# A change to a kernel

A Trainium2 kernel in Tile for eight cores. Each change is traced through the code before it is run; then its result is given, and at the end why.

## The inputs

From the reference program:

~~~python
D_MODEL = 1024
BATCH = 1
SEQ = 512
DEPTH = 2
N_MIXERS = 2
N_A_LAYERS = (DEPTH + 1) // 2
N_B_LAYERS = DEPTH // 2
SSM_GROUP = 16
SSM_GROUPS = D_MODEL // SSM_GROUP
SSM_STATE = 64
N_DIR = 2
DT_MIN = 1e-3
DT_MAX = 1e-1
CONV_WIDTH = 3
MEM_LEN = 256
XATTN_HEADS = 4
XATTN_HEAD_DIM = D_MODEL // XATTN_HEADS
D_FF = 4 * D_MODEL
EPS = 1e-6
kernel_name = "hybrid_s5_shortconv_encoder"
~~~

The reference program's inputs, by name, type and shape, before any split over the cores:

~~~text
x: bfloat16 [1, 512, 1024]
mem: bfloat16 [1, 256, 1024]
norm_mix: bfloat16 [2, 1024]
norm_xattn: bfloat16 [2, 1024]
norm_mem: bfloat16 [2, 1024]
norm_ffn: bfloat16 [2, 1024]
norm_final: bfloat16 [1024]
a_w_in: bfloat16 [1, 1024, 1024]
a_lambda_re: bfloat16 [1, 2, 64, 64]
a_lambda_im: bfloat16 [1, 2, 64, 64]
a_log_dt: bfloat16 [1, 2, 64]
a_b_re: bfloat16 [1, 2, 64, 64, 16]
a_b_im: bfloat16 [1, 2, 64, 64, 16]
a_c_re: bfloat16 [1, 2, 64, 16, 64]
a_c_im: bfloat16 [1, 2, 64, 16, 64]
a_d: bfloat16 [1, 64, 16]
a_w_glu: bfloat16 [1, 1024, 1024]
a_w_out: bfloat16 [1, 1024, 1024]
b_w_in: bfloat16 [1, 1024, 3072]
b_conv_w: bfloat16 [1, 3, 1024]
b_w_out: bfloat16 [1, 1024, 1024]
x_w_q: bfloat16 [2, 1024, 1024]
x_w_kv: bfloat16 [2, 1024, 2048]
x_w_o: bfloat16 [2, 1024, 1024]
f_w1: bfloat16 [2, 1024, 4096]
f_w2: bfloat16 [2, 4096, 1024]
~~~

## The kernel

This version passes the check below. Parts that the changes do not touch are left out, as marked.

~~~python
import math
from concourse import mybir
from concourse import masks
F32, BF16, F16 = mybir.dt.float32, mybir.dt.bfloat16, mybir.dt.float16
AF = mybir.ActivationFunctionType
OP = mybir.AluOpType
AX = mybir.AxisListType
ALL = ("core_a", "core_b", "hbm")
GROUPS = [list(range(8))]
EPS = 1e-6
MAGIC = 12582912.0
TWO_PI = 6.283185
HALF = 256
# ... lines 14 to 27 left out
def kernel(tc, ins, outs):
# ... lines 29 to 34 left out
    with ExitStack() as st:
        cst = st.enter_context(tc.sbuf_pool(name="cst", bufs=1))
        wp = st.enter_context(tc.sbuf_pool(name="wp", bufs=1))
        wk = st.enter_context(tc.sbuf_pool(name="wk", bufs=2))
        ex = st.enter_context(tc.sbuf_pool(name="ex", bufs=2))
        pp = st.enter_context(tc.psum_pool(name="pp", bufs=4))
        s5_scope = tc.sbuf_pool(name="s5", bufs=1)
        s5 = s5_scope.__enter__()
        def mm(shape=None, dt=F32):
            return pp.tile(shape or [128, 512], dt, name="mm", tag="mm", bufs=4)
        def mk(shape=None, dt=F32):
            return pp.tile(shape or [128, 512], dt, name="mk", tag="mk", bufs=1)
        def tr(shape, dt):
            return pp.tile(shape, dt, name="tr", tag="tr", bufs=2)
        def sm(shape, dt=F32):
            return pp.tile(shape, dt, name="sm", tag="sm", bufs=1)
        dma = nc.sync.dma_start
        V, S, G, T = nc.vector, nc.scalar, nc.gpsimd, nc.tensor
        gate = []
        def later(inst):
            for g in gate:
                tc.add_manual_dep(inst.ins, g.ins.name, mybir.DependencyInfo(
# ... lines 57 to 64 left out
        PRE = S.preload_act_table_set
        PRE("natural_log_exp_and_others")
        xs = s5.tile([128, 4, 128], BF16, name="xs")
        gt = cst.tile([128, 128], BF16, name="gt")
        gt2 = cst.tile([128, 128], BF16, name="gt2")
        ldt = cst.tile([128, 2], BF16, name="ldt")
# ... lines 71 to 79 left out
        br = s5.tile([128, 8, 16], BF16, name="br")
        bi = s5.tile([128, 8, 16], BF16, name="bi")
        cr0 = s5.tile([128, 2, 64], BF16, name="cr0")
        ci0 = s5.tile([128, 2, 64], BF16, name="ci0")
# ... lines 84 to 95 left out
        mem = cst.tile([128, 2, 1024], BF16, name="mem")
        w_k, w_v, w_q, w_o, w_1, w_2 = [], [], [], [], [], []
# ... lines 98 to 100 left out
        def load_layer(i):
            w_q.append(wload(f"w_q{i}", ins["x_w_q"][i], 256))
            w_o.append(wload(f"w_o{i}", ins["x_w_o"][i], 128))
            w_1.append(wload(f"w_1{i}", ins["f_w1"][i], 512, 2))
            w_2.append(wload(f"w_2{i}", ins["f_w2"][i], 1024, 2))
        idf = cst.tile([128, 128], F32, name="idf")
        masks.make_identity(nc, idf[:])
        idb = cst.tile([128, 128], BF16, name="idb")
        V.tensor_copy(idb[:], idf[:])
        idh = cst.tile([128, 128], F16, name="idh")
        V.tensor_copy(idh[:], idf[:])
        oneb = cst.tile([128, 1], BF16, name="oneb")
        V.memset(oneb[:], 1.0)
        epst = cst.tile([128, 1], F32, name="epst")
        V.memset(epst[:], EPS)
        halfpi = cst.tile([128, 1], F32, name="halfpi")
        V.memset(halfpi[:], math.pi / 2)
        E = s5.tile([128, 18], F32, name="E")
        io = dict(channel_multiplier=0, allow_small_or_imprecise_dtypes=True)
        G.iota(E[0:64, 0:8], [[-1, 8]], base=7, **io)
        G.iota(E[64:128, 0:8], [[1, 8]], base=0, **io)
        G.iota(E[0:64, 8:16], [[1, 8]], base=1, **io)
        G.iota(E[64:128, 8:16], [[-1, 8]], base=8, **io)
        G.iota(E[:, 16:18], [[7, 2]], base=1, **io)
        K64 = s5.tile([128, 64], F32, name="K64")
        G.iota(K64[:], [[1, 64]], base=0, **io)
        Z = s5.tile([128, 8, 240], F16, name="Z")
        V.memset(Z[:], 0.0)
        V.tensor_copy(Z[:, :, 112:128], idh[:].rearrange("p (g h) -> p g h", g=8))
        sent = []
        def allgather(stream, src, dst, pattern):
            with tc.collective(replica_groups=GROUPS, shared_outs=[dst], sems=1, stream=stream) as cc:
                (recv,) = cc.sems
                inc = cc.remote_dma_broadcast_einops(dst, src, remote_sem=recv, repeat=pattern)
                sent.append(cc.last_trigger)
                cc.wait_inc(recv, inc, acquire=[dst])
        def alltoall(stream, src, dst, pattern):
            with tc.collective(replica_groups=GROUPS, shared_outs=[dst], sems=1, stream=stream) as cc:
                (recv,) = cc.sems
                inc = cc.remote_dma_broadcast_einops(dst, src, remote_sem=recv, rearrange=pattern)
                sent.append(cc.last_trigger)
                cc.wait_inc(recv, inc, acquire=[dst])
        def partial_ss(h, nb):
            sq = wk.tile([128, nb * 128], BF16, name="sq", tag="sq")
            S.activation(sq[:], h, AF.Square)
            ps = sm([128, nb])
            for b in range(nb):
                T.matmul(ps[:, b:b + 1], sq[:, b * 128:(b + 1) * 128], oneb[:], start=True, stop=True)
            return ps
        def send_norm(half, h, g):
            pay = ex.tile([128, HALF // 2 + 2], F32, name=f"pay{half}", tag=f"pay{half}")
            S.activation(pay[:, 0:HALF // 2].bitcast(F16), h, AF.Copy, scale=g)
            ps = partial_ss(h, 2)
            V.tensor_copy(pay[:, HALF // 2:], ps[:])
            ev = ex.tile([128, 8, HALF // 2 + 2], F32, name=f"ev{half}", tag=f"ev{half}", bufs=1)
            allgather(f"s{half}", pay[:], ev[:], "R p f -> S p R f")
            return ev
        def stats(ssv, nb, power):
            t = wk.tile([128, nb], F32, name="sst", tag="sst", bufs=4)
            V.tensor_reduce(t[:], ssv.rearrange("p r b -> p b r"), axis=AX.X, op=OP.add)
            r = wk.tile([128, nb], F32, name="rst", tag="rst", bufs=4)
            S.activation(r[:], t[:], AF.Ln, scale=1.0 / 1024, bias=epst[:])
            S.activation(r[:], r[:], AF.Exp, scale=power)
            return r
        def rows(r, nb, name, ps=None):
            ps = tr([128, nb, 128], F32) if ps is None else ps
            for b in range(nb):
                T.transpose(ps[:, b, :], r[:, b:b + 1].to_broadcast([128, 128]), idf[:])
            t = wk.tile([128, nb * 128], F32, name=name, tag=name)
            S.activation(t[:], ps[:].rearrange("p b t -> p (b t)"), AF.Copy)
            return t
# ... lines 172 to 190 stand in the diff
        xsq = wk.tile([128, 128], BF16, name="xsq", tag="xsq")
        for c in range(2):
            pay = ex.tile([128, HALF // 2 + 2], F32, name=f"pay{c}", tag=f"pay{c}")
            for b in range(2):
                S.activation(xsq[:], xs[:, 2 * c + b, :], AF.Square, accum_out=pay[:, HALF // 2 + b:HALF // 2 + b + 1])
            evx.append(pay)
        for c in range(2):
            pay = evx[c]
            S.activation(pay[:, 0:HALF // 2].bitcast(F16), xps[:, 2 * c:2 * c + 2, :].rearrange("p b t -> p (b t)"), AF.Copy, scale=g_mix[0])
# ... lines 200 to 207 stand in the diff
        w_glu = wload("w_glu", ins["a_w_glu"][0], 128)
        w_out = wload("w_out", ins["a_w_out"][0], 128)
        load_layer(0)
        b_in = wp.tile([128, 3, 8, 128], BF16, name="b_in")
        for s_ in range(3):
            later(dma(out=b_in[:, s_], in_=ins["b_w_in"][0][:, bass.ds(pid * 128 + s_ * 1024, 128)].rearrange("(k p) n -> p k n", p=128)))
        b_out = wload("b_out", ins["b_w_out"][0], 128)
# ... lines 215 to 346 stand in the diff
            ps = mm([128, 8, 128], F16)
            for g in range(8):
# ... lines 349 to 354 stand in the diff
            for g in range(8):
# ... lines 356 to 372 stand in the diff
                g = g2 * 2 + gg
                for r, o, js in ((0, 128, slice(0, 7)), (1, 0, slice(1, 8))):
                    for n, ct in enumerate((Cr, nCi)):
                        T.matmul(ps[:, gg, o:o + 112], BZ[:, r, n, g, :], ct[:, g, js, :].rearrange("p j h -> p (j h)"),
                                 start=(n == 0), stop=(n == 1))
# ... lines 378 to 416 stand in the diff
            for gg in range(4):
                g = g4 * 4 + gg
                T.matmul(ps[:, gg, :], U[:, g, :], M[:, g, :], start=True, stop=False)
                for s_, c_ in ((sr, Cr), (si, nCi)):
                    T.matmul(ps[:, gg, :], s_[:, g, :], c_[:, g].rearrange("p j h -> p (j h)"), start=False, stop=(s_ is si))
            S.activation(zT[:, :, g4 * 4:(g4 + 1) * 4, :].rearrange("k j g h -> k g j h"), ps[:].rearrange("k g (j h) -> k g j h", j=8), AF.Gelu_apprx_tanh)
# ... lines 423 to 429 stand in the diff
            V.tensor_copy(t[:].rearrange("p (k j) -> p j k", j=8), zps[:, :, c * 32:(c + 1) * 32])
            z.append(t)
# ... lines 432 to 483 stand in the diff
            ps = partial_ss(h[c][:], 2)
            V.tensor_copy(pay[:, :, 64:65], ps[:].unsqueeze(2))
            rep = e2.tile([128, 4, 2, 65], F32, name=f"qr{c}", tag=f"qr{c}", bufs=1)
            V.tensor_copy(rep[:].rearrange("p a e t -> p a (e t)"), pay[:].rearrange("p e t -> p (e t)").unsqueeze(1).to_broadcast([128, 4, 130]))
# ... lines 488 to 496 stand in the diff
                    for k in range(8):
                        T.matmul(ps[:, d, :], w_q[i][:, k, d * 128:(d + 1) * 128], qe[c][:, k, 0:64].bitcast(F16), start=(k == 0), stop=(k == 7))
                qh = wk.tile([128, 2, 128], F16, name="qh", tag="qh")
# ... lines 500 to 511 stand in the diff
                    for d in range(2):
                        T.matmul(ps[:, 0:256], a_[:, d, :], b_[:, d, :], start=(n == 0), stop=(n == 5))
                        n += 1
# ... lines 515 to 538 stand in the diff
                allgather(f"s{c}", o[:].rearrange("p d t -> p (d t)"), e[:].rearrange("p r d t -> p r (d t)"), "R p f -> S p R f")
                out_.append(e)
            return out_
        def xattn_out(i, c, e):
            ps = mm([128, 2, 128])
# ... lines 544 to 558 stand in the diff
                for f in range(2):
                    ft = f2_ * 2 + f
                    for m in range(4):
                        T.matmul(ps[:, f, :], w_2[i][:, m, ft * 128:(ft + 1) * 128], a[:, m, :], start=(m == 0), stop=(m == 3))
                if f2_ % 2:
                    V.tensor_copy(part[:, 2 * f2_:2 * f2_ + 2, :], ps[:])
                else:
# ... lines 566 to 614 stand in the diff
            gcc = wk.tile([128, HALF], F32, name="gcc", tag="gcc")
            V.tensor_tensor(gcc[:], pss[2][:, 0:HALF], rw[1][:], op=OP.mult)
            gcs.append(gcc)
        ecv = []
        for c in range(2):
            o = c * HALF
            ps = mm()
            for t_ in range(3):
                T.matmul(ps[:, 0:HALF], dgw[:, t_, :], zc[:, o + t_:o + t_ + HALF], start=(t_ == 0), stop=(t_ == 2))
            zp = ex.tile([128, HALF], F16, name=f"zp{c}", tag=f"pl{c}")
            V.tensor_tensor(zp[:], ps[:, 0:HALF], gcs[c][:], op=OP.mult)
# ... lines 626 to 640 stand in the diff
            pt = tr([128, 2, 128], F16)
            for b in range(2):
                T.transpose(pt[:, b, :], hg[:, b * 128:(b + 1) * 128], idh[:])
            pay = ex.tile([128, HALF // 2 + 2], F32, name=f"pay{c}", tag=f"pay{c}")
            V.tensor_copy(pay[:, 0:HALF // 2].bitcast(F16), pt[:].rearrange("p b f -> p (b f)"))
            V.tensor_copy(pay[:, HALF // 2:], ps[:])
            ev = ex.tile([128, 8, HALF // 2 + 2], F32, name=f"ev{c}", tag=f"ev{c}", bufs=1)
            allgather(f"s{c}", pay[:], ev[:], "R p f -> S p R f")
            r = stats(ev[:, :, HALF // 2:], 2, -0.5)
            ott = e2.tile([128, 2, 8, 128], BF16, name=f"pt{c}", tag=f"pt{c}", bufs=1)
            for b in range(2):
                ot = ott[:, b]
# ... lines 653 to 655 stand in the diff
~~~

## The check

Each version is built for the chip and then run in the instruction-level simulator with its race detector on. The run must end, and the outputs must be finite and agree with the reference within bounds. A version can fail by a data race, a semaphore race, a deadlock, NaN or inf, wrong values, a read of memory that it has not written, or a refusal by the build. The simulator fills memory that was never written with NaN and refuses most reads of bytes that still belong to an earlier tile. Tile gives a tile its slot at its first write; tiles of one tag take their slots in the order in which the code first writes them, while other ready work may be reordered; a deadlock over slots is found when the kernel is built.

## Change 1, to the kernel above

~~~diff
--- before.py
+++ after.py
@@ -172,19 +172,20 @@
         def gathered(ps, w, rhs, n=8, col=slice(0, 128)):
             for k in range(n):
                 T.matmul(ps, w[:, k, col], rhs(k), start=(k == 0), stop=(k == n - 1))
+        ET = mybir.EngineType
+        order = tc.manual_schedule(engines={ET.PE, ET.Activation, ET.DVE})
+        order.__enter__()
         def gains(src, name, alloc=None):
             gps = (alloc or tr)([128, 128], BF16)
             T.transpose(gps[:], src[:], idb[:])
             t = cst.tile([128, 128], F32, name=name)
             V.tensor_copy(t[:], gps[:])
             return t
-        act_order = tc.manual_schedule(engines={mybir.EngineType.Activation})
-        act_order.__enter__()
-        V.tensor_copy(gt[64:72, :].rearrange("g (r p) -> g r p", r=2), ldt[64:72, :].unsqueeze(2).to_broadcast([8, 2, 64]))
-        gc0 = gains(gt, "gc0")
         xps = tr([128, 4, 128], BF16)
         for b in range(4):
             T.transpose(xps[:, b, :], xs[:, b, :], idb[:])
+        V.tensor_copy(gt[64:72, :].rearrange("g (r p) -> g r p", r=2), ldt[64:72, :].unsqueeze(2).to_broadcast([8, 2, 64]))
+        gc0 = gains(gt, "gc0")
         h = [cst.tile([128, HALF], F32, name=f"h{c}") for c in range(2)]
         g_mix = [gc0[:, 32:33], gc0[:, 33:34]]
         evx = []
@@ -200,8 +201,6 @@
             ev = ex.tile([128, 8, HALF // 2 + 2], F32, name=f"ev{c}", tag=f"ev{c}", bufs=1)
             allgather(f"s{c}", pay[:], ev[:], "R p f -> S p R f")
             evx[c] = ev
-        for c in range(2):
-            V.tensor_copy(h[c][:], xps[:, 2 * c:2 * c + 2, :].rearrange("p b t -> p (b t)"))
         gate[:] = sent[-2:]
         later(dma(out=mem[:], in_=ins["mem"][0].rearrange("(b p) f -> p b f", p=128)))
         load_kv(0)
@@ -215,132 +214,133 @@
         load_kv(1)
         lre, lim = gc0[:, 0:8], gc0[:, 8:16]
         sc = lambda n, w: s5.tile([128, 8, w], F32, name=n)
+        s8 = lambda n: s5.tile([128, 8], F32, name=n)
         dt = s5.tile([128, 8], F32, name="dt")
         S.activation(dt[:], gc0[:, 64:72], AF.Exp)
+        for c in range(2):
+            S.activation(h[c][:], xps[:, 2 * c:2 * c + 2, :].rearrange("p b t -> p (b t)"), AF.Copy)
+        den, tmp8, qre, qim, am1 = s8("den"), s8("tmp8"), s8("qre"), s8("qim"), s8("am1")
+        V.tensor_tensor(den[:], lre, lre, op=OP.mult)
+        V.tensor_tensor(tmp8[:], lim, lim, op=OP.mult)
+        V.tensor_tensor(den[:], den[:], tmp8[:], op=OP.add)
+        V.reciprocal(den[:], den[:])
         alp = s5.tile([128, 8], F32, name="alp")
-        V.tensor_tensor(alp[:], lre, dt[:], op=OP.mult)
         tau = s5.tile([128, 8], F32, name="tau")
         V.scalar_tensor_tensor(tau[:], lim, 1.0 / (2 * math.pi), dt[:], op0=OP.mult, op1=OP.mult)
+        V.tensor_tensor(alp[:], lre, dt[:], op=OP.mult)
         Eb = E[:].unsqueeze(1).to_broadcast([128, 8, 18])
         mag = sc("mag", 18)
-        V.tensor_tensor(mag[:], Eb, alp[:].unsqueeze(2).to_broadcast([128, 8, 18]), op=OP.mult)
-        S.activation(mag[:], mag[:], AF.Exp)
         ang = s5.tile([128, 8, 18], F32, name="ang")
         rnd = s5.tile([128, 8, 18], F32, name="rnd")
         V.tensor_tensor(ang[:], Eb, tau[:].unsqueeze(2).to_broadcast([128, 8, 18]), op=OP.mult)
+        V.tensor_tensor(mag[:], Eb, alp[:].unsqueeze(2).to_broadcast([128, 8, 18]), op=OP.mult)
         V.tensor_scalar(rnd[:], ang[:], MAGIC, MAGIC, op0=OP.add, op1=OP.subtract)
         V.tensor_tensor(ang[:], ang[:], rnd[:], op=OP.subtract)
+        S.activation(mag[:], mag[:], AF.Exp)
+        cps = tr([128, 2, 128], BF16)
+        T.transpose(cps[:, 0, :], cr0[:].rearrange("q r p -> q (r p)"), idb[:])
+        T.transpose(cps[:, 1, :], ci0[:].rearrange("q r p -> q (r p)"), idb[:])
+        Cre = s5.tile([128, 8, 16], F16, name="Cre")
+        nCim = s5.tile([128, 8, 16], F16, name="nCim")
+        PRE("trig_and_small")
+        sinp, cosp = sc("sinp", 18), sc("cosp", 18)
+        S.activation(sinp[:], ang[:], AF.Sin, scale=TWO_PI)
+        aang = s5.tile([128, 8, 18], F32, name="aang")
+        S.activation(aang[:], ang[:], AF.Abs)
+        S.activation(cosp[:], aang[:], AF.Sin, scale=-TWO_PI, bias=halfpi[:])
         rot = s5.tile([128, 8, 64], F32, name="rot")
         rrd = s5.tile([128, 8, 64], F32, name="rrd")
         V.tensor_tensor(rot[:], K64[:].unsqueeze(1).to_broadcast([128, 8, 64]), ang[:, :, 17:18].to_broadcast([128, 8, 64]), op=OP.mult)
         V.tensor_scalar(rrd[:], rot[:], MAGIC, MAGIC, op0=OP.add, op1=OP.subtract)
         V.tensor_tensor(rot[:], rot[:], rrd[:], op=OP.subtract)
-        cps = tr([128, 2, 128], BF16)
-        T.transpose(cps[:, 0, :], cr0[:].rearrange("q r p -> q (r p)"), idb[:])
-        T.transpose(cps[:, 1, :], ci0[:].rearrange("q r p -> q (r p)"), idb[:])
-        Cre = s5.tile([128, 8, 16], F16, name="Cre")
-        nCim = s5.tile([128, 8, 16], F16, name="nCim")
-        S.activation(Cre[:], cps[:, 0, :].rearrange("q (g h) -> q g h", g=8), AF.Copy)
-        S.activation(nCim[:], cps[:, 1, :].rearrange("q (g h) -> q g h", g=8), AF.Copy, scale=-1.0)
-        sinp, cosp = sc("sinp", 18), sc("cosp", 18)
-        PRE("trig_and_small")
-        S.activation(sinp[:], ang[:], AF.Sin, scale=TWO_PI)
-        aang = s5.tile([128, 8, 18], F32, name="aang")
-        S.activation(aang[:], ang[:], AF.Abs)
-        S.activation(cosp[:], aang[:], AF.Sin, scale=-TWO_PI, bias=halfpi[:])
         sinr = s5.tile([128, 8, 64], F16, name="sinr")
         cosr = s5.tile([128, 8, 64], F16, name="cosr")
         S.activation(sinr[:], rot[:], AF.Sin, scale=TWO_PI)
-        S.activation(rot[:], rot[:], AF.Abs)
-        S.activation(cosr[:], rot[:], AF.Sin, scale=-TWO_PI, bias=halfpi[:])
+        arot = rrd
+        S.activation(arot[:], rot[:], AF.Abs)
+        S.activation(cosr[:], arot[:], AF.Sin, scale=-TWO_PI, bias=halfpi[:])
         PRE("natural_log_exp_and_others")
+        S.activation(Cre[:], cps[:, 0, :].rearrange("q (g h) -> q g h", g=8), AF.Copy)
+        S.activation(nCim[:], cps[:, 1, :].rearrange("q (g h) -> q g h", g=8), AF.Copy, scale=-1.0)
         are, aim = [s5.tile([128, 8, 16], F16, name=n) for n in ("are", "aim")]
         ar1, ai1 = s5.tile([128, 8], F32, name="ar1"), s5.tile([128, 8], F32, name="ai1")
+        V.tensor_tensor(ai1[:], mag[:, :, 16], sinp[:, :, 16], op=OP.mult)
+        V.tensor_tensor(aim[:], mag[:, :, 0:16], sinp[:, :, 0:16], op=OP.mult)
         V.tensor_tensor(ar1[:], mag[:, :, 16], cosp[:, :, 16], op=OP.mult)
-        V.tensor_tensor(ai1[:], mag[:, :, 16], sinp[:, :, 16], op=OP.mult)
         V.tensor_tensor(are[:], mag[:, :, 0:16], cosp[:, :, 0:16], op=OP.mult)
-        V.tensor_tensor(aim[:], mag[:, :, 0:16], sinp[:, :, 0:16], op=OP.mult)
+        a1i = ai1[:]
+        V.tensor_scalar(am1[:], ar1[:], -1.0, None, op0=OP.add)
+        t8 = s8("t8")
+        V.tensor_tensor(tmp8[:], a1i, lim, op=OP.mult)
+        V.tensor_tensor(qre[:], am1[:], lre, op=OP.mult)
+        V.tensor_tensor(qim[:], a1i, lre, op=OP.mult)
+        V.tensor_tensor(t8[:], am1[:], lim, op=OP.mult)
+        V.tensor_tensor(qre[:], qre[:], tmp8[:], op=OP.add)
+        V.tensor_tensor(qim[:], qim[:], t8[:], op=OP.subtract)
+        V.tensor_tensor(qre[:], qre[:], den[:], op=OP.mult)
+        V.tensor_tensor(qim[:], qim[:], den[:], op=OP.mult)
+        def cmul(eng, o_re, o_im, xr, xi, yr, yi, shape, tag, neg=False, mid=None):
+            t = []
+            for n in range(2):
+                big = s5.tile([128, 2, 5 if len(shape) == 4 else 8] + shape[2:], F16, name=f"{tag}{n}", tag=f"{tag}{n}", bufs=1)[:, :, 0:shape[1]]
+                t += [big[:, 0], big[:, 1]]
+            eng.tensor_tensor(t[0], xr, yr, op=OP.mult)
+            eng.tensor_tensor(t[1], xi, yi, op=OP.mult)
+            eng.tensor_tensor(o_re, t[0], t[1], op=OP.add if neg else OP.subtract)
+            if mid:
+                mid()
+            eng.tensor_tensor(t[2], xr, yi, op=OP.mult)
+            eng.tensor_tensor(t[3], xi, yr, op=OP.mult)
+            eng.tensor_tensor(o_im, t[2], t[3], op=OP.subtract if neg else OP.add)
+        Bre = s5.tile([128, 8, 16], F16, name="Bre")
+        Bim = s5.tile([128, 8, 16], F16, name="Bim")
+        q3 = lambda t: t[:].unsqueeze(2).to_broadcast([128, 8, 16])
+        cmul(V, Bre[:], Bim[:], q3(qre), q3(qim), br[:], bi[:], [128, 8, 16], "rq")
+        gc = gains(gt2, "gc", mk)
+        rs = [stats(evx[c][:, :, HALF // 2:], 2, -0.5) for c in range(2)]
         dec = s5.tile([128, 8, 64], F32, name="dec")
-        V.tensor_copy(dec[:], mag[:, :, 17:18].to_broadcast([128, 8, 64]))
-        V.memset(dec[:, :, 0:1], 0.0)
-        rx = []
-        for c in range(2):
-            r = stats(evx[c][:, :, HALF // 2:], 2, -0.5)
-            rx.append(rows(r, 2, "rb"))
-        usb = s5.tile([128, 8, 64], F16, name="usb")
+        G.tensor_copy(dec[:], mag[:, :, 17:18].to_broadcast([128, 8, 64]))
+        G.memset(dec[:, :, 0:1], 0.0)
+        psu = []
         for c in range(2):
             ps = mm()
             gathered(ps[:, 0:HALF], w_in, lambda k: evx[c][:, k, 0:HALF // 2].bitcast(F16))
-            V.tensor_tensor(usb[:, :, c * 32:(c + 1) * 32].rearrange("p j k -> p k j"),
-                            ps[:, 0:HALF].rearrange("p (k j) -> p k j", j=8),
-                            rx[c][:].rearrange("p (k j) -> p k j", j=8), op=OP.mult)
+            psu.append(ps)
+        rx = [rows(rs[c], 2, "rb") for c in range(2)]
+        usb = s5.tile([128, 8, 64], F16, name="usb")
+        def put_u():
+            for c in range(2):
+                V.tensor_tensor(usb[:, :, c * 32:(c + 1) * 32].rearrange("p j k -> p k j"),
+                                psu[c][:, 0:HALF].rearrange("p (k j) -> p k j", j=8),
+                                rx[c][:].rearrange("p (k j) -> p k j", j=8), op=OP.mult)
+        sh4 = [128, 8, 8, 16]
+        pw = lambda t, o, gs: t[:, :, o:o + 8].unsqueeze(3).to_broadcast(sh4)[:, gs]
+        vec = lambda t, gs: t[:].unsqueeze(2).to_broadcast(sh4)[:, gs]
+        WTre = s5.tile(sh4, F16, name="WTre")
+        WTim = s5.tile(sh4, F16, name="WTim")
+        Cr = s5.tile(sh4, F16, name="Cr")
+        nCi = s5.tile(sh4, F16, name="nCi")
+        for eng, tag, gs in ((G, "pt", slice(5, 8)), (V, "rv", slice(0, 5))):
+            cmul(eng, WTre[:, gs], WTim[:, gs], pw(are, 0, gs), pw(aim, 0, gs), vec(Bre, gs), vec(Bim, gs),
+                 [128, gs.stop - gs.start, 8, 16], tag, mid=put_u if eng is V else None)
         psU = mm([128, 8, 64])
         for g in range(8):
             for j in range(8):
                 T.matmul(psU[:, g, :], Z[:, g, (7 - j) * 16:(7 - j) * 16 + 128], usb[:, j, :], start=(j == 0), stop=(j == 7))
         U = s5.tile([128, 8, 64], F16, name="U")
         V.tensor_copy(U[:], psU[:])
-        def memory_stats():
-            mss = cst.tile([128, 2], F32, name="mss")
-            msq = wk.tile([128, 1024], BF16, name="msq", tag="mh", bufs=1)
-            for b in range(2):
-                S.activation(msq[:], mem[:, b, :], AF.Square, accum_out=mss[:, b:b + 1])
-            rm = cst.tile([128, 2], F32, name="rm")
-            S.activation(rm[:], mss[:], AF.Ln, scale=1.0 / 1024, bias=epst[:])
-            S.activation(rm[:], rm[:], AF.Exp, scale=-0.5)
-            rmb = rows(rm, 2, "rmb", sm([128, 2, 128]))
-            memT = cst.tile([128, 8, 256], BF16, name="memT")
-            for k2 in range(2):
-                ps = mk([128, 4, 256], BF16)
-                for k in range(4):
-                    for b in range(2):
-                        T.transpose(ps[:, k, b * 128:(b + 1) * 128], mem[:, b, (k2 * 4 + k) * 128:(k2 * 4 + k + 1) * 128], idb[:])
-                V.tensor_copy(memT[:, k2 * 4:(k2 + 1) * 4, :], ps[:])
-            return rm, rmb, memT
-        gc = gains(gt2, "gc", mk)
-        rm, rmb, memT = memory_stats()
-        s8 = lambda n: s5.tile([128, 8], F32, name=n)
-        den, tmp8, qre, qim, am1 = s8("den"), s8("tmp8"), s8("qre"), s8("qim"), s8("am1")
-        V.tensor_tensor(den[:], lre, lre, op=OP.mult)
-        V.tensor_tensor(tmp8[:], lim, lim, op=OP.mult)
-        V.tensor_tensor(den[:], den[:], tmp8[:], op=OP.add)
-        V.reciprocal(den[:], den[:])
-        a1i = ai1[:]
-        V.tensor_scalar(am1[:], ar1[:], -1.0, None, op0=OP.add)
-        V.tensor_tensor(qre[:], am1[:], lre, op=OP.mult)
-        V.tensor_tensor(tmp8[:], a1i, lim, op=OP.mult)
-        V.tensor_tensor(qre[:], qre[:], tmp8[:], op=OP.add)
-        V.tensor_tensor(qre[:], qre[:], den[:], op=OP.mult)
-        V.tensor_tensor(qim[:], a1i, lre, op=OP.mult)
-        V.tensor_tensor(tmp8[:], am1[:], lim, op=OP.mult)
-        V.tensor_tensor(qim[:], qim[:], tmp8[:], op=OP.subtract)
-        V.tensor_tensor(qim[:], qim[:], den[:], op=OP.mult)
-        def cmul(eng, o_re, o_im, xr, xi, yr, yi, shape, tag, neg=False):
-            t = []
-            for n in range(2):
-                big = s5.tile([128, 2] + shape[1:], F16, name=f"{tag}{n}", tag=f"{tag}{n}", bufs=1)
-                t += [big[:, 0], big[:, 1]]
-            eng.tensor_tensor(t[0], xr, yr, op=OP.mult)
-            eng.tensor_tensor(t[1], xi, yi, op=OP.mult)
-            eng.tensor_tensor(o_re, t[0], t[1], op=OP.add if neg else OP.subtract)
-            eng.tensor_tensor(t[2], xr, yi, op=OP.mult)
-            eng.tensor_tensor(t[3], xi, yr, op=OP.mult)
-            eng.tensor_tensor(o_im, t[2], t[3], op=OP.subtract if neg else OP.add)
-        Bre = s5.tile([128, 8, 16], F16, name="Bre")
-        Bim = s5.tile([128, 8, 16], F16, name="Bim")
-        q3 = lambda t: t[:].unsqueeze(2).to_broadcast([128, 8, 16])
-        cmul(V, Bre[:], Bim[:], q3(qre), q3(qim), br[:], bi[:], [128, 8, 16], "rv")
-        sh4 = [128, 8, 8, 16]
-        pw = lambda t, o: t[:, :, o:o + 8].unsqueeze(3).to_broadcast(sh4)
-        vec = lambda t: t[:].unsqueeze(2).to_broadcast(sh4)
-        WTre = s5.tile(sh4, F16, name="WTre")
-        WTim = s5.tile(sh4, F16, name="WTim")
-        cmul(V, WTre[:], WTim[:], pw(are, 0), pw(aim, 0), vec(Bre), vec(Bim), sh4, "rv")
-        Cr = s5.tile(sh4, F16, name="Cr")
-        nCi = s5.tile(sh4, F16, name="nCi")
-        for eng, tag, gs in ((G, "pt", slice(2, 8)), (V, "rw", slice(0, 2))):
-            ng = gs.stop - gs.start
-            cmul(eng, Cr[:, gs], nCi[:, gs], pw(are, 8)[:, gs], pw(aim, 8)[:, gs], vec(Cre)[:, gs], vec(nCim)[:, gs], [128, ng, 8, 16], tag, neg=True)
+        BZ = s5.tile([128, 2, 2, 8, 16], F16, name="BZ")
+        G.memset(BZ[:], 0.0)
+        for n, t in enumerate((Bre, Bim)):
+            V.tensor_copy(BZ[0:64, 0, n], t[0:64])
+            V.tensor_copy(BZ[64:128, 1, n], t[64:128])
+        mss = cst.tile([128, 2], F32, name="mss")
+        msq = wk.tile([128, 1024], BF16, name="msq", tag="mh", bufs=1)
+        for b in range(2):
+            S.activation(msq[:], mem[:, b, :], AF.Square, accum_out=mss[:, b:b + 1])
+        rm = cst.tile([128, 2], F32, name="rm")
+        S.activation(rm[:], mss[:], AF.Ln, scale=1.0 / 1024, bias=epst[:])
+        S.activation(rm[:], rm[:], AF.Exp, scale=-0.5)
         Win = []
         for t in (WTre, WTim):
             o = s5.tile([128, 8, 128], F16, name=f"Win{len(Win)}")
@@ -349,6 +349,9 @@
                 T.transpose(ps[:, g, :], t[:, g].rearrange("p j h -> p (j h)"), idh[:])
             S.activation(o[:], ps[:], AF.Copy)
             Win.append(o)
+        for eng, tag, gs in ((G, "pt", slice(3, 8)), (V, "rv", slice(0, 3))):
+            cmul(eng, Cr[:, gs], nCi[:, gs], pw(are, 8, gs), pw(aim, 8, gs), vec(Cre, gs), vec(nCim, gs),
+                 [128, gs.stop - gs.start, 8, 16], tag, neg=True)
         w16 = []
         for n in range(2):
             ps = mm([128, 8, 64])
@@ -356,17 +359,38 @@
                 T.matmul(ps[0:64, g, 1:64], Win[n][:, g, 0:64], U[:, g, 0:63], start=True, stop=True)
                 T.matmul(ps[64:128, g, 1:64], Win[n][:, g, 64:128], U[:, g, 63:0:-1], start=True, stop=True)
             o = s5.tile([128, 8, 64], F16, name=f"w16{n}")
-            V.memset(o[:, :, 0:1], 0.0)
-            S.activation(o[:, :, 1:64], ps[:, :, 1:64], AF.Copy)
+            G.memset(o[:, :, 0:1], 0.0)
+            (V.tensor_copy if n else S.copy)(o[:, :, 1:64], ps[:, :, 1:64])
             w16.append(o)
+        PRE("gelu_apprx_tanh_and_others")
+        s3 = [128, 8, 64]
+        ta = lambda n, dt_=F16: s5.tile(s3, dt_, name=n, tag=n, bufs=1)
+        p1, p2, p3, p4 = ta("p1"), ta("p2"), ta("p3"), ta("p4")
+        wr, wi = ta("wr"), ta("wi")
+        tt = V.tensor_tensor
+        tt(p1[:], w16[0][:], cosr[:], op=OP.mult)
+        tt(p4[:], w16[0][:], sinr[:], op=OP.mult)
+        tt(p2[:], w16[1][:], sinr[:], op=OP.mult)
+        tt(wr[:], p1[:], p2[:], op=OP.add)
+        tt(p3[:], w16[1][:], cosr[:], op=OP.mult)
+        tt(wi[:], p3[:], p4[:], op=OP.subtract)
+        hr, hi_ = ta("hr"), ta("hi")
+        f2 = lambda t: t[:].rearrange("p g k -> p (g k)")
+        V.tensor_tensor_scan(f2(hr), f2(dec), f2(wr), 0.0, op0=OP.mult, op1=OP.add)
+        V.tensor_tensor_scan(f2(hi_), f2(dec), f2(wi), 0.0, op0=OP.mult, op1=OP.add)
+        sr, si = ta("sr"), ta("si")
+        q1, q2, q3_, q4 = ta("p1"), ta("p2"), ta("p3"), ta("p4")
+        for gs in (slice(0, 4), slice(4, 8)):
+            tt(q1[:, gs], hr[:, gs], cosr[:, gs], op=OP.mult)
+            tt(q2[:, gs], hi_[:, gs], sinr[:, gs], op=OP.mult)
+            tt(q3_[:, gs], hr[:, gs], sinr[:, gs], op=OP.mult)
+            tt(q4[:, gs], hi_[:, gs], cosr[:, gs], op=OP.mult)
+            for o_, a_, b_, op_ in ((sr, q1, q2, OP.subtract), (si, q3_, q4, OP.add)):
+                tt(o_[0:64, gs], a_[0:64, gs], b_[0:64, gs], op=op_)
+                tt(o_[64:128, gs, ::-1], a_[64:128, gs], b_[64:128, gs], op=op_)
         Ssb = s5.tile([16, 8, 240], F16, name="Ssb")
         dg = s5.tile([16, 8, 16], F32, name="dg")
         G.tensor_tensor(dg[:], db[:], idf[0:16, 0:16].unsqueeze(1).to_broadcast([16, 8, 16]), op=OP.mult)
-        BZ = s5.tile([128, 2, 2, 8, 16], F16, name="BZ")
-        G.memset(BZ[:], 0.0)
-        for n, t in enumerate((Bre, Bim)):
-            V.tensor_copy(BZ[0:64, 0, n], t[0:64])
-            V.tensor_copy(BZ[64:128, 1, n], t[64:128])
         for g2 in range(4):
             ps = mm([16, 2, 256])
             for gg in range(2):
@@ -378,39 +402,73 @@
                 for n, (bt, ct) in enumerate(((Bre, Cre), (Bim, nCim))):
                     T.matmul(ps[:, gg, 112:128], bt[:, g, :], ct[:, g, :], start=(n == 0), stop=(n == 1))
             S.activation(Ssb[:, 2 * g2:2 * g2 + 2, :], ps[:, :, 0:240], AF.Copy)
-        V.tensor_tensor(Ssb[:, :, 112:128], Ssb[:, :, 112:128], dg[:], op=OP.add)
+            if g2 % 2:
+                gs = slice(2 * g2 - 2, 2 * g2 + 2)
+                G.tensor_tensor(Ssb[:, gs, 112:128], Ssb[:, gs, 112:128], dg[:, gs], op=OP.add)
         M = s5.tile([128, 8, 128], F16, name="M")
         for g4 in range(2):
             ps = mm([128, 4, 128])
             for j in range(8):
                 T.matmul(ps[:], Z[0:16, 0, (7 - j) * 16:(7 - j) * 16 + 128], Ssb[:, g4 * 4:(g4 + 1) * 4, (7 - j) * 16:(7 - j) * 16 + 128], start=(j == 0), stop=(j == 7))
             S.activation(M[:, g4 * 4:(g4 + 1) * 4, :], ps[:], AF.Copy)
-        PRE("gelu_apprx_tanh_and_others")
-        s3 = [128, 8, 64]
-        ta = lambda n, dt_=F16: s5.tile(s3, dt_, name=n, tag=n, bufs=1)
-        p1, p2, p3, p4 = ta("p1"), ta("p2"), ta("p3"), ta("p4")
-        wr, wi = ta("wr"), ta("wi")
-        tt = V.tensor_tensor
-        tt(p1[:], w16[0][:], cosr[:], op=OP.mult)
-        tt(p2[:], w16[1][:], sinr[:], op=OP.mult)
-        tt(wr[:], p1[:], p2[:], op=OP.add)
-        tt(p3[:], w16[1][:], cosr[:], op=OP.mult)
-        tt(p4[:], w16[0][:], sinr[:], op=OP.mult)
-        tt(wi[:], p3[:], p4[:], op=OP.subtract)
-        hr, hi_ = ta("hr"), ta("hi")
-        f2 = lambda t: t[:].rearrange("p g k -> p (g k)")
-        V.tensor_tensor_scan(f2(hr), f2(dec), f2(wr), 0.0, op0=OP.mult, op1=OP.add)
-        V.tensor_tensor_scan(f2(hi_), f2(dec), f2(wi), 0.0, op0=OP.mult, op1=OP.add)
-        sr, si = ta("sr"), ta("si")
-        q1, q2, q3_, q4 = ta("p1"), ta("p2"), ta("p3"), ta("p4")
-        tt(q1[:], hr[:], cosr[:], op=OP.mult)
-        tt(q2[:], hi_[:], sinr[:], op=OP.mult)
-        tt(sr[0:64], q1[0:64], q2[0:64], op=OP.subtract)
-        tt(sr[64:128, :, ::-1], q1[64:128], q2[64:128], op=OP.subtract)
-        tt(q3_[:], hr[:], sinr[:], op=OP.mult)
-        tt(q4[:], hi_[:], cosr[:], op=OP.mult)
-        tt(si[0:64], q3_[0:64], q4[0:64], op=OP.add)
-        tt(si[64:128, :, ::-1], q3_[64:128], q4[64:128], op=OP.add)
+        g_mem = [gc[:, 16:24], gc[:, 24:32]]
+        g_xat = [gc[:, 34:35], gc[:, 35:36]]
+        g_ffn = [gc[:, 36:37], gc[:, 37:38]]
+        g_fin = gc[:, 38:39]
+        memT = cst.tile([128, 8, 256], BF16, name="memT")
+        def mem_transposed():
+            for k2 in range(2):
+                ps = mk([128, 4, 256], BF16)
+                for k in range(4):
+                    for b in range(2):
+                        T.transpose(ps[:, k, b * 128:(b + 1) * 128], mem[:, b, (k2 * 4 + k) * 128:(k2 * 4 + k + 1) * 128], idb[:])
+                S.activation(memT[:, k2 * 4:(k2 + 1) * 4, :], ps[:], AF.Copy)
+        mh = ml = None
+        def gained(i, ks):
+            for k in ks:
+                S.activation(mh[:, k, :], memT[:, k, :], AF.Copy, scale=g_mem[i][:, k:k + 1])
+                mt_ = wk.tile([128, 256], F32, name="mt_", tag="mt_")
+                G.tensor_scalar(mt_[:], memT[:, k, :], g_mem[i][:, k:k + 1], None, op0=OP.mult)
+                G.tensor_tensor(ml[:, k, :], mt_[:], mh[:, k, :], op=OP.subtract)
+        kv = [tuple(cst.tile([128, 2, 256], F16, name=f"{n}{i}") for n in ("kh", "kl", "vv")) for i in range(2)]
+        def kv_pieces(i):
+            nonlocal mh, ml
+            mh = wk.tile([128, 8, 256], F16, name="mh", tag="mh", bufs=1)
+            ml = wk.tile([128, 8, 256], F16, name="ml", tag="ml", bufs=1)
+            for ks in (range(0, 4), range(4, 8)):
+                gained(i, ks)
+                yield
+            kh, kl, vv = kv[i]
+            for d in range(2):
+                ps = mk()
+                for n, m_ in enumerate((mh, ml)):
+                    for k in range(8):
+                        T.matmul(ps[:, 0:256], w_k[i][:, k, d * 128:(d + 1) * 128], m_[:, k, :],
+                                 start=(n == 0 and k == 0), stop=(n == 1 and k == 7))
+                yield
+                kf = wk.tile([128, 256], F32, name="kf", tag="kf")
+                V.tensor_tensor(kf[:], ps[:, 0:256], rmb[:], op=OP.mult)
+                S.activation(kh[:, d, :], kf[:], AF.Copy)
+                G.tensor_tensor(kl[:, d, :], kf[:], kh[:, d, :], op=OP.subtract)
+            for b in range(2):
+                ps = mk()
+                for k in range(8):
+                    T.matmul(ps[:, 0:256], mh[:, k, b * 128:(b + 1) * 128], w_v[i][:, k, :], start=(k == 0), stop=(k == 7))
+                yield
+                S.activation(vv[:, b, :], ps[:, 0:256], AF.Copy, scale=rm[:, b:b + 1])
+        fillers = []
+        def fill():
+            while fillers:
+                try:
+                    next(fillers[0])
+                    return
+                except StopIteration:
+                    fillers.pop(0)
+        mem_transposed()
+        rmb = rows(rm, 2, "rmb")
+        fillers.append(kv_pieces(0))
+        fill()
+        fill()
         zT = s5.tile([64, 8, 8, 16], F16, name="zT")
         for g4 in range(2):
             ps = mm([64, 4, 128])
@@ -423,7 +481,6 @@
         zps = tr([128, 8, 64], F16)
         for j in range(8):
             T.transpose(zps[:, j, :], zT[:, j].rearrange("k g h -> k (g h)"), idh[0:64, 0:64])
-        act_order.__exit__(None, None, None)
         z, evz = [], []
         for c in range(2):
             t = cst.tile([128, HALF], F16, name=f"z{c}")
@@ -432,52 +489,25 @@
             e = ex.tile([128, 8, HALF], F16, name=f"eg{c}", tag=f"eg{c}")
             allgather(f"s{c}", t[:], e[:], "R p f -> S p R f")
             evz.append(e)
-        g_mem = [gc[:, 16:24], gc[:, 24:32]]
-        g_xat = [gc[:, 34:35], gc[:, 35:36]]
-        g_ffn = [gc[:, 36:37], gc[:, 37:38]]
-        g_fin = gc[:, 38:39]
+        fill()
+        fill()
         evg = []
         for c in range(2):
             ps = mm()
             gathered(ps[:, 0:HALF], w_glu, lambda k: evz[c][:, k, :])
             th = wk.tile([128, HALF], F16, name="th", tag="th")
-            last_tanh = S.activation(th[:], ps[:, 0:HALF], AF.Tanh, scale=0.5)
+            S.activation(th[:], ps[:, 0:HALF], AF.Tanh, scale=0.5)
             z2 = ex.tile([128, HALF], F16, name=f"z2{c}", tag=f"pl{c}")
             V.scalar_tensor_tensor(z2[:], th[:], 1.0, z[c][:], op0=OP.add, op1=OP.mult)
             e = ex.tile([128, 8, HALF], F16, name=f"eg{c}", tag=f"eg{c}")
             allgather(f"s{c}", z2[:], e[:], "R p f -> S p R f")
             evg.append(e)
-        with tc.issue_after(last_tanh.ins):
-            PRE("natural_log_exp_and_others")
-        for c in range(2):
-            ps = mm()
-            gathered(ps[:, 0:HALF], w_out, lambda k: evg[c][:, k, :])
-            V.scalar_tensor_tensor(h[c][:], ps[:, 0:HALF], 0.5, h[c][:], op0=OP.mult, op1=OP.add)
-        def memory_kv(i):
-            mh = wk.tile([128, 8, 256], F16, name="mh", tag="mh", bufs=1)
-            ml = wk.tile([128, 8, 256], F16, name="ml", tag="ml", bufs=1)
-            for k in range(8):
-                S.activation(mh[:, k, :], memT[:, k, :], AF.Copy, scale=g_mem[i][:, k:k + 1])
-                V.scalar_tensor_tensor(ml[:, k, :], memT[:, k, :], g_mem[i][:, k:k + 1], mh[:, k, :], op0=OP.mult, op1=OP.subtract)
-            kh = cst.tile([128, 2, 256], F16, name=f"kh{i}")
-            kl = cst.tile([128, 2, 256], F16, name=f"kl{i}")
-            vv = cst.tile([128, 2, 256], F16, name=f"vv{i}")
-            for d in range(2):
-                ps = mk()
-                for n, m_ in enumerate((mh, ml)):
-                    for k in range(8):
-                        T.matmul(ps[:, 0:256], w_k[i][:, k, d * 128:(d + 1) * 128], m_[:, k, :],
-                                 start=(n == 0 and k == 0), stop=(n == 1 and k == 7))
-                kf = wk.tile([128, 256], F32, name="kf", tag="kf")
-                V.tensor_tensor(kf[:], ps[:, 0:256], rmb[:], op=OP.mult)
-                S.activation(kh[:, d, :], kf[:], AF.Copy)
-                V.tensor_tensor(kl[:, d, :], kf[:], kh[:, d, :], op=OP.subtract)
-            for b in range(2):
-                ps = mk()
-                for k in range(8):
-                    T.matmul(ps[:, 0:256], mh[:, k, b * 128:(b + 1) * 128], w_v[i][:, k, :], start=(k == 0), stop=(k == 7))
-                S.activation(vv[:, b, :], ps[:, 0:256], AF.Copy, scale=rm[:, b:b + 1])
-            return kh, kl, vv
+        PRE("natural_log_exp_and_others")
+        fill()
+        fill()
+        s5_scope.__exit__(None, None, None)
+        wp = st.enter_context(tc.sbuf_pool(name="wp1", bufs=1, reuse_waits="tile"))
+        e2 = st.enter_context(tc.sbuf_pool(name="e2", bufs=1, reuse_waits="tile"))
         def xattn_send(i, c):
             pay = e2.tile([128, 2, 65], F32, name=f"qp{c}", tag=f"qp{c}")
             S.activation(pay[:, :, 0:64].bitcast(F16), h[c][:].rearrange("p (e t) -> p e t", e=2), AF.Copy, scale=g_xat[i])
@@ -488,9 +518,24 @@
             ev = e2.tile([128, 8, 65], F32, name=f"qe{c}", tag=f"qe{c}", bufs=1)
             alltoall(f"s{c}", rep[:].rearrange("p a e t -> p (a e) t"), ev[:], "R p S f -> S p R f")
             return ev
+        qe = []
+        for c in range(2):
+            ps = mm()
+            gathered(ps[:, 0:HALF], w_out, lambda k: evg[c][:, k, :])
+            V.scalar_tensor_tensor(h[c][:], ps[:, 0:HALF], 0.5, h[c][:], op0=OP.mult, op1=OP.add)
+            qe.append(xattn_send(0, c))
+        fill()
+        gate[:] = sent[-1:]
+        load_layer(1)
+        fillers.append(kv_pieces(1))
         def attention(i, qe, kv):
             kh, kl, vv = kv
-            q, sc_, p_, out_ = [], [], [], []
+            r_, q, sc_, p_, out_ = [], [], [], [], []
+            for c in range(2):
+                r = stats(qe[c][:, :, 64:65], 1, -0.5)
+                r16 = wk.tile([128, 1], F32, name="r16", tag="r16")
+                V.tensor_scalar(r16[:], r[:], 1.0 / 16, None, op0=OP.mult)
+                r_.append(r16)
             for c in range(2):
                 ps = mm([128, 2, 128])
                 for d in range(2):
@@ -500,12 +545,9 @@
                 ql = wk.tile([128, 2, 128], F16, name="ql", tag="ql")
                 S.activation(qh[:], ps[:], AF.Copy)
                 V.tensor_tensor(ql[:], ps[:], qh[:], op=OP.subtract)
-                r = stats(qe[c][:, :, 64:65], 1, -0.5)
-                r16 = wk.tile([128, 1], F32, name="r16", tag="r16")
-                V.tensor_scalar(r16[:], r[:], 1.0 / 16, None, op0=OP.mult)
-                q.append((qh, ql, r16))
+                q.append((qh, ql))
             for c in range(2):
-                qh, ql, r16 = q[c]
+                qh, ql = q[c]
                 ps = mm()
                 n = 0
                 for a_, b_ in ((qh, kh), (qh, kl), (ql, kh)):
@@ -515,24 +557,28 @@
                 mx = wk.tile([128, 1], F32, name="mx", tag="mx")
                 V.reduce_max(mx[:], ps[:, 0:256], axis=AX.X)
                 nm = wk.tile([128, 1], F32, name="nm", tag="nm")
-                V.scalar_tensor_tensor(nm[:], mx[:], -1.0, r16[:], op0=OP.mult, op1=OP.mult)
+                V.scalar_tensor_tensor(nm[:], mx[:], -1.0, r_[c][:], op0=OP.mult, op1=OP.mult)
                 pe = wk.tile([128, 256], F16, name="pe", tag="pe")
                 sm_ = wk.tile([128, 1], F32, name="smx", tag="smx")
-                S.activation(pe[:], ps[:, 0:256], AF.Exp, scale=r16[:], bias=nm[:], accum_out=sm_[:])
+                S.activation(pe[:], ps[:, 0:256], AF.Exp, scale=r_[c][:], bias=nm[:], accum_out=sm_[:])
+                p_.append((pe, sm_))
+            fill()
+            for c in range(2):
+                pe, sm_ = p_[c]
                 V.reciprocal(sm_[:], sm_[:])
                 pn = wk.tile([128, 256], F16, name="pn", tag="pn")
                 V.tensor_scalar(pn[:], pe[:], sm_[:], None, op0=OP.mult)
-                p_.append(pn)
-            for c in range(2):
                 pt = tr([128, 2, 128], F16)
                 for b in range(2):
-                    T.transpose(pt[:, b, :], p_[c][:, b * 128:(b + 1) * 128], idh[:])
+                    T.transpose(pt[:, b, :], pn[:, b * 128:(b + 1) * 128], idh[:])
                 pts = wk.tile([128, 2, 128], F16, name="pts", tag="pts")
                 V.tensor_copy(pts[:], pt[:])
+                sc_.append(pts)
+            for c in range(2):
                 ps = mm([128, 2, 128])
                 for d in range(2):
                     for b in range(2):
-                        T.matmul(ps[:, d, :], vv[:, b, d * 128:(d + 1) * 128], pts[:, b, :], start=(b == 0), stop=(b == 1))
+                        T.matmul(ps[:, d, :], vv[:, b, d * 128:(d + 1) * 128], sc_[c][:, b, :], start=(b == 0), stop=(b == 1))
                 o = ex.tile([128, 2, 128], F16, name=f"o{c}", tag=f"pl{c}")
                 S.activation(o[:], ps[:], AF.Copy)
                 e = ex.tile([128, 8, 2, 128], F16, name=f"eg{c}", tag=f"eg{c}")
@@ -544,15 +590,14 @@
             for k in range(8):
                 T.matmul(ps[:], w_o[i][:, k, :], e[:, (k // 2) * 2:(k // 2) * 2 + 2, k % 2, :], start=(k == 0), stop=(k == 7))
             V.tensor_tensor(h[c][:], ps[:].rearrange("p e t -> p (e t)"), h[c][:], op=OP.add)
-        def mlp_core(i, c, ev):
-            a = e2.tile([128, 4, HALF], BF16, name="a", tag="a", bufs=2)
-            for m in range(4):
+        def up(i, c, ev, a, ms):
+            for m in ms:
                 ps = mm()
                 gathered(ps[:, 0:HALF], w_1[i], lambda k: ev[:, k, 0:HALF // 2].bitcast(F16), col=slice(m * 128, (m + 1) * 128))
                 rl = wk.tile([128, HALF], F16, name="rl", tag="rl")
                 S.activation(rl[:], ps[:, 0:HALF], AF.Relu)
                 V.tensor_tensor(a[:, m, :], rl[:], rl[:], op=OP.mult)
-            r2 = rows(stats(ev[:, :, HALF // 2:], 2, -1.0), 2, "rb")
+        def down(i, c, a):
             part = e2.tile([128, 8, HALF], BF16, name=f"pt{c}", tag=f"pt{c}", bufs=1)
             for f2_ in range(4):
                 ps = mm([128, 2, HALF])
@@ -566,49 +611,54 @@
                     S.activation(part[:, 2 * f2_:2 * f2_ + 2, :], ps[:], AF.Copy)
             rv = e2.tile([128, 8, HALF], BF16, name=f"rv{c}", tag=f"rv{c}", bufs=1)
             alltoall(f"s{c}", part[:], rv[:], "R p S f -> S p R f")
-            return rv, r2
-        def mlp_out(i, c, rv, r2):
+            return rv
+        def mlp_out(c, rv, r2):
             ps = mm()
             for r in range(8):
                 T.matmul(ps[:, 0:HALF], idb[:], rv[:, r, :], start=(r == 0), stop=(r == 7))
             t = wk.tile([128, HALF], F32, name="mt", tag="mt")
             V.tensor_tensor(t[:], ps[:, 0:HALF], r2[:], op=OP.mult)
             V.tensor_tensor(h[c][:], t[:], h[c][:], op=OP.add)
-        def attn(i, qe, kv):
-            oe = attention(i, qe, kv)
+        def attn_mlp(i, qe, after):
+            oe = attention(i, qe, kv[i])
+            fill()
             ev = []
             for c in range(2):
                 xattn_out(i, c, oe[c])
                 ev.append(send_norm(c, h[c][:], g_ffn[i]))
-            return ev
-        def mlp(i, ev):
-            rv = [mlp_core(i, c, ev[c]) for c in range(2)]
-            for c in range(2):
-                mlp_out(i, c, *rv[c])
-        s5_scope.__exit__(None, None, None)
-        wp = st.enter_context(tc.sbuf_pool(name="wp1", bufs=1, reuse_waits="tile"))
-        e2 = st.enter_context(tc.sbuf_pool(name="e2", bufs=1, reuse_waits="tile"))
-        qe = [xattn_send(0, c) for c in range(2)]
-        kv0 = memory_kv(0)
-        gate[:] = sent[-1:]
-        load_layer(1)
-        evf = attn(0, qe, kv0)
-        mlp(0, evf)
+            fill()
+            a = [e2.tile([128, 4, HALF], BF16, name="a", tag="a", bufs=2) for c in range(2)]
+            st0 = stats(ev[0][:, :, HALF // 2:], 2, -1.0)
+            up(i, 0, ev[0], a[0], range(4))
+            st1 = stats(ev[1][:, :, HALF // 2:], 2, -1.0)
+            up(i, 1, ev[1], a[1], range(1))
+            rv0 = down(i, 0, a[0])
+            r20 = rows(st0, 2, "rb")
+            up(i, 1, ev[1], a[1], range(1, 4))
+            rv1 = down(i, 1, a[1])
+            r21 = rows(st1, 2, "rb")
+            mlp_out(0, rv0, r20)
+            x0 = after(0)
+            fill()
+            mlp_out(1, rv1, r21)
+            return [x0, after(1)]
+        evc = attn_mlp(0, qe, lambda c: send_norm(c, h[c][:], g_mix[1]))
         dgw = cst.tile([128, 3, 128], BF16, name="dgw")
         for t_ in range(3):
             G.tensor_scalar(dgw[:, t_, :], idf[:], gc[:, 39 + t_:40 + t_], None, op0=OP.mult)
         zc = cst.tile([128, 514], F16, name="zc")
         G.memset(zc[:, 0:1], 0.0)
         G.memset(zc[:, 513:514], 0.0)
-        evc = [send_norm(c, h[c][:], g_mix[1]) for c in range(2)]
         gcs = []
         for c in range(2):
-            rw = [rows(stats(evc[c][:, :, HALF // 2:], 2, pw_), 2, nm_) for pw_, nm_ in ((-1.0, "rb"), (-0.5, "rc"))]
+            stt = [stats(evc[c][:, :, HALF // 2:], 2, pw_) for pw_ in (-1.0, -0.5)]
             pss = []
             for s_ in (2, 0, 1):
                 ps = mm()
                 gathered(ps[:, 0:HALF], b_in[:, s_], lambda k: evc[c][:, k, 0:HALF // 2].bitcast(F16))
                 pss.append(ps)
+                if s_ == 2:
+                    rw = [rows(stt[n_], 2, nm_) for n_, nm_ in enumerate(("rb", "rc"))]
             vr = wk.tile([128, HALF], F32, name="vr", tag="vr")
             V.tensor_tensor(vr[:], pss[0][:, 0:HALF], rw[0][:], op=OP.mult)
             V.tensor_tensor(zc[:, 1 + c * HALF:1 + (c + 1) * HALF], pss[1][:, 0:HALF], vr[:], op=OP.mult)
@@ -626,15 +676,17 @@
             e = ex.tile([128, 8, HALF], F16, name=f"eg{c}", tag=f"eg{c}")
             allgather(f"s{c}", zp[:], e[:], "R p f -> S p R f")
             ecv.append(e)
+        fill()
+        fill()
+        qe = []
         for c in range(2):
             ps = mm()
             gathered(ps[:, 0:HALF], b_out, lambda k: ecv[c][:, k, :])
             V.tensor_tensor(h[c][:], ps[:, 0:HALF], h[c][:], op=OP.add)
-        qe = [xattn_send(1, c) for c in range(2)]
-        kv1 = memory_kv(1)
-        evf = attn(1, qe, kv1)
-        mlp(1, evf)
-        for c in range(2):
+            qe.append(xattn_send(1, c))
+        while fillers:
+            fill()
+        def finish(c):
             hg = wk.tile([128, HALF], F16, name="hg", tag="hg")
             S.activation(hg[:], h[c][:], AF.Copy, scale=g_fin)
             ps = partial_ss(h[c][:], 2)
@@ -653,3 +705,5 @@
                 V.tensor_scalar(ot, ev[:, :, b * 64:(b + 1) * 64].bitcast(F16), r[:, b:b + 1], None, op0=OP.mult)
                 t0 = c * HALF + b * 128
                 dma(out=out[0, t0:t0 + 128, :], in_=ot.rearrange("p r f -> p (r f)"))
+        attn_mlp(1, qe, finish)
+        order.__exit__(None, None, None)
~~~

### Trace

1. Hunks in order.
 - ~172: `manual_schedule` now covers PE, Activation and DVE, and `xps` takes its "tr" slot before `gc0`.
 - ~200: the two `h[c]` copies move to ACT, after `dt`.
 - ~215: the S5 setup is reordered. `t8` is new, `arot = rrd`, `cmul` gets `mid` and tags "rq"/"rv"/"pt". `dec` moves to G, `psu` holds two "mm" tiles, and WT/Cr are split between G and V.
 - ~349: `w16` is split between S and V, and the scan moves before `Ssb`.
 - ~378: `dg` is added in halves on G; `kv_pieces` becomes a generator driven by `fill()`; "mk" and "mh" are held across yields.
 - ~432 to 488: the s5 exit is earlier in the text, and `xattn_send` goes into the `w_out` loop.
 - ~500 to 566: attention is regrouped, and the MLP is split into `up` and `down`.
 - ~566 to end: `attn_mlp(i, qe, after)`, `rw` inside the `s_` loop, and `finish`.

2. "tr" has 2 slots and PE, ACT and DVE are fixed in text order. Can a slot wait close a cycle? First writes run `xps`, gc0's `gps`, `cps`, rows 0, rows 1, rmb, `zps`. `cps` needs the `gps` slot, freed by `V.tensor_copy(t[:], gps[:])`, which is earlier in V's order. Rows 0 needs the `xps` slot, whose last readers are the two `S.activation(h[c][:], xps...)`, earlier on ACT. Rows 1 needs the slot of `cps`, read by `Cre` and `nCim` on ACT, also earlier. No release stands behind its waiter.

3. "mm" has 4 slots. `psu[0]`, `psu[1]` take two, `psU` the third, the first Win transpose the fourth. The second Win needs a `psu` slot, freed by `put_u`. `put_u` runs in V's `cmul` after `eng.tensor_tensor(o_re, ...)`, before V's `U` copy. It needs `rx`, whose PE transposes and ACT copies precede `psU` in text. The G pass of the loop has `mid=None`, and G reads no PSUM, in line with the Trainium skill's rule that GpSimd cannot reach it.

4. `cmul` shapes. For [128,8,16], `big` is [128,2,8,16]. For gs 5:8 it is [128,2,5,8,16] cut to 3, and `big[:, 0]` is [128,3,8,16], matching `pw` and `vec`. Widths 5+3 for WT and 3+5 for Cr cover all eight groups. Scratch in bytes: old 2·4096 + 2·3072 + 2·1024 = 16384; new 2·512 + 2·2560 + 2·2560 = 11264. s5 shrinks by about 5 KiB; `mt_` adds 2 KiB to wk. The total cannot be formed from the printed lines.

5. Values in the moved arithmetic. `den` = lre²+lim² and `tmp8` is consumed by that add before being rewritten as ai1·lim. qre = (am1·lre + ai1·lim)·den, and qim = (ai1·lre − am1·lim)·den with `t8`: the old formulas. `arot` overwrites `rrd` after V's `rot - rrd` read it; the Abs needs `rot`, the result of that same instruction. The old code overwrote `rot`; the new `cosr` reads `arot`. Equal results.

6. Activation tables. `mag` Exp stands before `PRE("trig_and_small")`; the stats and `rm` use Ln/Exp after the next PRE and before gelu's. Between the gelu PRE and the last Tanh stand only Copy, Gelu and Tanh: `rows(rm...)` and `gained` use Copy. `xattn_send`'s Square and the later stats come after the final PRE. No function sits under the wrong set on the printed lines.

7. The scan block. `q1 = ta("p1")` waits for old p1, last read by `tt(wr...)`, earlier in V's order; p4 is last read by `wi`. Halves 0:4 and 4:8 write all of `sr`, `si`. Inputs at 64:128 both start in partition 64's quadrant. `w16` column 0 is written by `G.memset(o[:, :, 0:1], 0.0)`; columns 1:64 by S for n=0 and V for n=1. `dec` is copied then cleared at column 0, both on G on overlapping bytes, which Tile tracks.

8. `Ssb` halves: g2=1 gives gs 0:4, g2=3 gives 4:8. M's matmuls for g4 read exactly those groups. All operands of the G add are SBUF, which GpSimd can reach. BZ is cleared on G before the V copies, and its first PE read comes later.

9. Generator counts. One `kv_pieces` yields 2 + 2 + 2 = 6 times; the seventh `next` does the last `vv` write and ends. For layer 0: two fills before `zT`, two after the z sends, two after Tanh make six; the fill after `w_out` is the seventh, before `attention(0, ...)`. For layer 1: one inside attention, two in `attn_mlp`, one after `x0`, two after `zp` make six, and `while fillers` finishes it before `attn_mlp(1, ...)`. So `kh`, `kl`, `vv` are all written before their readers in text. In the second `attn_mlp`, `fill()` does nothing.

10. "mk" has one slot and is held over a yield. Does another writer come between? `gc` and both memT passes precede. Within the generator, the next `mk()` follows the read of `ps`; the second generator starts only after the first ends. "mh" is shared with `msq`, last used before `rm`; layer 1's `mh` waits for layer 0's `vv` matmuls, earlier on PE. `rmb` is bound before the first fill, and its only wk tag use is that one.

11. s5 exit. The last s5 reader on the printed lines is the `zps` transpose of `zT`, before the z sends. The fills in between use cst, wp, wk and PSUM. `e2` and `wp1` carry `reuse_waits="tile"`, so their first writes wait on the old tiles. `wp` is rebound before `load_layer(1)`. The exit now lies inside `order`; whether that matters to the builder is not printed.

12. MLP. "a" has 2 slots, taken by c=0 and c=1. `r20` and `r21` fill the two "rb" slots until their `mlp_out`; the next `rb` rows come after both. `after(0)` reuses "ev0": its readers `stats(ev[0])` and `up(i, 0, ...)` are earlier. "rst" has 4 slots and at most four live. "sm" is read by `V.tensor_copy` before each next `partial_ss`.

13. Short-conv loop: c=0 holds three "mm" tiles, c=1's first takes the fourth, its second waits for V's `vr` multiply, which needs `rw[0]`; those transposes are on PE right after s_=2's matmuls, so before the blocked matmul. With `rw` moved after all three it would still hold. The conv reads `zc` after both chunks are written.

14. `finish(0)` blocks V on the last s0 gather before `mlp_out(1)`. The gather needs each core's own send, already issued in text; `rv1`'s alltoall was triggered earlier still. No core waits on something behind its own wait. `ott` reuses "pt0" after part 0's send, long complete by the time `rv0` is read.

15. Weighing: no fault found. The riskiest access is the "mk" accumulator kept over yields under fixed engine order, closed by the generator reading `ps` before its next `mk()` and by the six-yield count. What remains open is the builder's treatment of a pool closing inside the ordered region and the space left for `mt_`. The forecast is that the version passes.

Verdict before the run: it passes the check (chance of passing: 75 in 100).

### Result

The version passed the check.

## Why change 1 passed

A near version deadlocked:

~~~text
concourse.bass_interp.DeadlockException: Deadlock detected!
Tile mt__945 (needed by I-946, InstTensorScalarPtr from kernel.py::432) is waiting for a slot of tag 'mt_' (without tag= or offset=, a tile's tag is its name) of pool 'wk' (bufs=2); all of that tag's slots are held by mt__937, mt__941.
Tile mh_934 (needed by I-936, InstActivation from kernel.py::430) is waiting for a slot of tag 'mh' (without tag= or offset=, a tile's tag is its name) of pool 'wk' (bufs=1); all of that tag's slots are held by mh_693.
If the tiles on a line above must be live at the same time, raise bufs= for their tag or give some of them another tag.
[cut]
~~~

From that version to this one (the hunks that bear on the fault; 5 others are left out):

~~~diff
--- before.py
+++ after.py
@@ -636,6 +643,4 @@
             mlp_out(1, rv1, r21)
             return [x0, after(1)]
-        m1 = gained(1)
-        fillers.append(kv_pieces(1, m1))
         evc = attn_mlp(0, qe, lambda c: send_norm(c, h[c][:], g_mix[1]))
         dgw = cst.tile([128, 3, 128], BF16, name="dgw")
~~~

The place most likely to break is the one-slot tag "mh" under an engine order fixed to the text. In the near version `m1 = gained(1)` stood before `attn_mlp(0, ...)`. It requested layer 1's `mh` while `mh_693`, layer 0's tile, was still held, as the message shows. Layer 0's matmuls that still had to read it therefore stood later in the text; the near version's fill calls are not printed, but the next code after that request is `attn_mlp(0, ...)`.

The message names the wait: `mh_934`, needed by the ACT instruction I-936, waits for "mh", which `mh_693` holds. With ACT fixed, nothing behind I-936 on that queue could run. A PE matmul that needs such a result stops too, and with PE fixed so does everything behind it, layer 0's remaining matmuls included. The "mt_" line is likely a consequence: `mt__937` and `mt__941` are held because `G.tensor_tensor(ml...)` needs the `mh` that I-936 never writes.

In this version `mh = wk.tile(...)` and `ml` sit at the head of `kv_pieces(i)`. `fill()` advances only `fillers[0]` and pops it at `StopIteration`, so layer 1's tiles are first written after layer 0's last `vv` matmul in text. The slot's last PE reader therefore always stands ahead of its next ACT writer.

The rule comes from the message and the code: a tile waits for its tag's slot, and under `manual_schedule` the releasing reader must not stand behind the waiter, on its queue or on one that waits for it.

On a chip. No chip run of this version is shown, and a pass in the simulator leaves that open.

The trace in hindsight. The forecast was right. Step 10 decided it: "the second generator starts only after the first ends", and "layer 1's `mh` waits for layer 0's `vv` matmuls, earlier on PE". Step 9 recounts correctly: six yields (2 + 2 + 2), with the seventh `next` finishing layer 0 before attention.

Step 4 is true: its sums 16384 and 11264 hold, and the total cannot be formed from the printed lines. The build settled the doubt: space sufficed.

Step 14 is unsupported in its last sentence: "`ott` reuses "pt0" after part 0's send, long complete by the time `rv0` is read". `rv0` landing shows the peers' pushes arrived, not that this core's own send finished reading; the slot reuse is ordered by Tile's tracking of the tile's readers.

The result settles step 11's doubt about closing the pool inside `order`. Steps 6 and 11 rest partly on left-out lines.

To carry over. When a change fixes engine order and spreads work through generators, check for each one-slot tag that the old tile's last reader stands, in text order, before the first write of the next tile of that tag.
